# Reordering the intra-chunk score, mask and output steps of the HGRN head pipeline on VectorE and TensorE

A Trainium2 kernel in raw Bass, reviewed for correctness before it was run.

## The reference

~~~python
import jax, jax.numpy as jnp
from jax import lax
import numpy as np
D_MODEL = 1024
BATCH = 1
SEQ = 2048
DEPTH = 2
CTX_LEN = 256
GRID_W = 64
N_MIXERS = 2
HGRN_HEADS = 8
HGRN_HEAD_DIM = D_MODEL // HGRN_HEADS
HGRN_WIDTH = HGRN_HEADS * HGRN_HEAD_DIM
CHUNK = 64
POOL_WINDOWS = (2, 4, 8, 16)
POOL_WIDTH = D_MODEL
POOL_GROUPS = len(POOL_WINDOWS)
POOL_GROUP_DIM = POOL_WIDTH // POOL_GROUPS
N_HGRN_LAYERS = (DEPTH + 1) // 2
N_POOL_LAYERS = DEPTH // 2
EPS = 1e-6
kernel_name = 'hybrid_hgrn2_pool_prefix_dit'
def rmsnorm(x, w):
    xf = x.astype(jnp.float32)
    y = xf * lax.rsqrt(jnp.mean(xf * xf, axis=-1, keepdims=True) + EPS)
    return (y * w.astype(jnp.float32)).astype(x.dtype)
def _adaln(cond, w, b):
    mod = jax.nn.silu(cond) @ w + b
    return jnp.split(mod[:, None, :], 3, axis=-1)
def lower_bounds(logits):
    lg = jnp.concatenate([logits, jnp.zeros_like(logits[:1])], axis=0).astype(jnp.float32)
    p = jax.nn.softmax(lg, axis=0)
    return jnp.cumsum(p, axis=0)[: logits.shape[0]]
def _heads(a):
    b, t, _ = a.shape
    return a.reshape(b, t, HGRN_HEADS, HGRN_HEAD_DIM).transpose(0, 2, 1, 3)
def _chunk(a):
    b, h, t, d = a.shape
    return a.reshape(b, h, t // CHUNK, CHUNK, d)
def _inter_chunk_states(k_c, v_c, b_c, s0):
    b_last = b_c[:, :, :, -1]
    k_end = k_c * jnp.exp(b_last[:, :, :, None, :] - b_c)
    u = jnp.einsum('bhnck,bhncv->bhnkv', k_end, v_c)
    decay = jnp.exp(b_last)
    def step(s, inp):
        d_n, u_n = inp
        return d_n[..., None] * s + u_n, s
    s_final, s_prev = lax.scan(step, s0, (jnp.moveaxis(decay, 2, 0), jnp.moveaxis(u, 2, 0)))
    return jnp.moveaxis(s_prev, 0, 2), s_final
def gla_forward(q, k, v, log_f, s0):
    b, h, t, _ = q.shape
    q_c, k_c, v_c = _chunk(q), _chunk(k), _chunk(v)
    b_c = jnp.cumsum(_chunk(log_f), axis=3)
    s_prev, _ = _inter_chunk_states(k_c, v_c, b_c, s0)
    o_inter = jnp.einsum('bhnck,bhnkv->bhncv', q_c * jnp.exp(b_c), s_prev)
    b_mid = b_c[:, :, :, CHUNK // 2 - 1:CHUNK // 2]
    a = jnp.einsum('bhnck,bhnsk->bhncs', q_c * jnp.exp(b_c - b_mid), k_c * jnp.exp(b_mid - b_c))
    a = jnp.where(jnp.tril(jnp.ones((CHUNK, CHUNK), dtype=bool)), a, 0.0)
    o_intra = jnp.einsum('bhncs,bhnsv->bhncv', a, v_c)
    return (o_inter + o_intra).reshape(b, h, t, -1)
def gla_final_state(k, v, log_f, s0):
    k_c, v_c = _chunk(k), _chunk(v)
    b_c = jnp.cumsum(_chunk(log_f), axis=3)
    _, s_final = _inter_chunk_states(k_c, v_c, b_c, s0)
    return s_final
def _rev(a):
    return jnp.flip(a, axis=2)
def _hgrn2_gates(h, w_in, lb):
    f_f, f_b, i = jnp.split((h @ w_in[:, : 3 * HGRN_WIDTH]).astype(jnp.float32), 3, axis=-1)
    out = []
    for d, f_pre in enumerate((f_f, f_b)):
        f = lb[d] + (1.0 - lb[d]) * jax.nn.sigmoid(f_pre)
        out.append((_heads(1.0 - f), _heads(jnp.log(f))))
    return out[0], out[1], _heads(i)
def hgrn2_final_states(h, w_in, lb):
    (k_f, lf_f), (k_b, lf_b), v = _hgrn2_gates(h, w_in, lb)
    zeros = jnp.zeros(v.shape[:2] + (HGRN_HEAD_DIM, HGRN_HEAD_DIM), jnp.float32)
    s_f = gla_final_state(k_f, v, lf_f, zeros)
    s_b = gla_final_state(_rev(k_b), _rev(v), _rev(lf_b), zeros)
    return s_f, s_b
def hgrn2_mixer(h, w_in, lb, gnorm_w, w_out, s0_f, s0_b):
    bsz, t, _ = h.shape
    (k_f, lf_f), (k_b, lf_b), v = _hgrn2_gates(h, w_in, lb)
    q, z = jnp.split(h @ w_in[:, 3 * HGRN_WIDTH:], 2, axis=-1)
    q = _heads(jax.nn.silu(q).astype(jnp.float32)) * (HGRN_HEAD_DIM ** -0.5)
    o_f = gla_forward(q, k_f, v, lf_f, s0_f)
    o_b = _rev(gla_forward(_rev(q), _rev(k_b), _rev(v), _rev(lf_b), s0_b))
    o = (o_f + o_b).transpose(0, 2, 1, 3)
    o = rmsnorm(o, gnorm_w.reshape(HGRN_HEADS, HGRN_HEAD_DIM))
    o = o.reshape(bsz, t, HGRN_WIDTH).astype(h.dtype) * jax.nn.silu(z)
    return o @ w_out
def _centred_mean(u, w):
    length = u.shape[-2]
    csum = jnp.concatenate([jnp.zeros_like(u[..., :1, :]), jnp.cumsum(u, axis=-2)], axis=-2)
    t = jnp.arange(length)
    lo = jnp.clip(t - w // 2, 0, length)
    hi = jnp.clip(t - w // 2 + w, 0, length)
    s = jnp.take(csum, hi, axis=-2) - jnp.take(csum, lo, axis=-2)
    return s / (hi - lo).astype(u.dtype)[:, None]
def pool_mixer(h, rows, row_len, w_in, w_grp, scale, w_out):
    bsz, t, _ = h.shape
    u, z = jnp.split(h @ w_in, 2, axis=-1)
    ug = u.astype(jnp.float32).reshape(bsz, rows, row_len, POOL_GROUPS, POOL_GROUP_DIM)
    pooled = jnp.stack([_centred_mean(ug[..., g, :], w) for g, w in enumerate(POOL_WINDOWS)], axis=-2) - ug
    y = jnp.einsum('brwgi,gio->brwgo', pooled, w_grp).reshape(bsz, t, POOL_WIDTH) * scale
    return (y.astype(h.dtype) * jax.nn.silu(z)) @ w_out
def setup_inputs(seed: int = 0) -> dict:
    key = jax.random.key(seed)
    ks = jax.random.split(key, 18)
    d, e, g = D_MODEL, HGRN_WIDTH, POOL_GROUP_DIM
    n = jax.random.normal
    return {
        'x': n(ks[0], (BATCH, SEQ, d), jnp.float32),
        'c': n(ks[1], (BATCH, d), jnp.float32),
        'ctx': n(ks[2], (BATCH, CTX_LEN, d), jnp.float32),
        'c_ctx': n(ks[3], (d,), jnp.float32),
        'ada_w': n(ks[4], (DEPTH, d, 3 * d), jnp.float32) * (0.5 * d ** -0.5),
        'ada_b': n(ks[5], (DEPTH, 3 * d), jnp.float32) * 0.02,
        'norm_w': 1.0 + 0.05 * n(ks[6], (DEPTH, d), jnp.float32),
        'hgrn_w_in': n(ks[7], (N_HGRN_LAYERS, d, 5 * e), jnp.float32) * d ** -0.5,
        'hgrn_lb_logits': 0.1 * n(ks[8], (N_HGRN_LAYERS, 2, e), jnp.float32),
        'hgrn_gnorm_w': 1.0 + 0.05 * n(ks[9], (N_HGRN_LAYERS, e), jnp.float32),
        'hgrn_w_out': n(ks[10], (N_HGRN_LAYERS, e, d), jnp.float32) * e ** -0.5,
        'pool_w_in': n(ks[11], (N_POOL_LAYERS, d, 2 * POOL_WIDTH), jnp.float32) * d ** -0.5,
        'pool_w_grp': n(ks[12], (N_POOL_LAYERS, POOL_GROUPS, g, g), jnp.float32) * g ** -0.5,
        'pool_scale': 1.0 + 0.05 * n(ks[13], (N_POOL_LAYERS, POOL_WIDTH), jnp.float32),
        'pool_w_out': n(ks[14], (N_POOL_LAYERS, POOL_WIDTH, d), jnp.float32) * POOL_WIDTH ** -0.5,
        'final_norm_w': 1.0 + 0.05 * n(ks[15], (d,), jnp.float32),
    }
def reference(x, c, ctx, c_ctx, ada_w, ada_b, norm_w, hgrn_w_in, hgrn_lb_logits, hgrn_gnorm_w,
              hgrn_w_out, pool_w_in, pool_w_grp, pool_scale, pool_w_out, final_norm_w):
    rows = x.shape[1] // GRID_W
    lbs = lower_bounds(hgrn_lb_logits)
    h_ctx = ctx
    for i in range(DEPTH):
        is_hgrn = (i % N_MIXERS == 0)
        j = i // N_MIXERS
        ctx_update = any(l % N_MIXERS == 0 for l in range(i + 1, DEPTH))
        shift, scale, gate = _adaln(c, ada_w[i], ada_b[i])
        hx = rmsnorm(x, norm_w[i]) * (1.0 + scale) + shift
        if is_hgrn or ctx_update:
            c_shift, c_scale, c_gate = _adaln(c_ctx[None, :], ada_w[i], ada_b[i])
            hc = rmsnorm(h_ctx, norm_w[i]) * (1.0 + c_scale) + c_shift
        if is_hgrn:
            s_f, s_b = hgrn2_final_states(hc, hgrn_w_in[j], lbs[j])
            x = x + gate * hgrn2_mixer(hx, hgrn_w_in[j], lbs[j], hgrn_gnorm_w[j], hgrn_w_out[j], s_f, s_b)
            if ctx_update:
                zeros = jnp.zeros_like(s_f)
                h_ctx = h_ctx + c_gate * hgrn2_mixer(hc, hgrn_w_in[j], lbs[j], hgrn_gnorm_w[j], hgrn_w_out[j], zeros, zeros)
        else:
            x = x + gate * pool_mixer(hx, rows, GRID_W, pool_w_in[j], pool_w_grp[j], pool_scale[j], pool_w_out[j])
            if ctx_update:
                h_ctx = h_ctx + c_gate * pool_mixer(hc, 1, hc.shape[1], pool_w_in[j], pool_w_grp[j], pool_scale[j], pool_w_out[j])
    return rmsnorm(x, final_norm_w)
_drawn_inputs = setup_inputs
def setup_inputs(seed=0):
    import zlib
    import numpy as np
    out = dict(_drawn_inputs(seed))
    spreads = {}
    factors = {'ctx': 8.0,
     'c_ctx': 8.0,
     'norm_w': 3.191,
     'hgrn_lb_logits': 8.0,
     'hgrn_gnorm_w': 5.732,
     'pool_scale': 6.186}
    for name, (base, spread) in spreads.items():
        noise = np.random.default_rng([zlib.crc32(name.encode()), seed]).standard_normal(out[name].shape)
        drawn = base * np.exp(spread * noise) if base else spread * noise
        out[name] = __import__('jax').numpy.asarray(drawn.astype(out[name].dtype))
    for name, factor in factors.items():
        out[name] = (out[name] * factor).astype(out[name].dtype)
    return out
~~~

## The kernel before

This version passed the check below.

Parts that the change does not touch are left out, as marked.

~~~python
import concourse.bass as bass
from concourse import mybir
from contextlib import ExitStack
FP32 = mybir.dt.float32
FP32R = mybir.dt.float32r
BF16 = mybir.dt.bfloat16
U8 = mybir.dt.uint8
ALU = mybir.AluOpType
ACT = mybir.ActivationFunctionType
P = 128
D = 1024
KT = D // P
SEQ = 2048
CTX = 256
NCOL = CTX + SEQ
BLK = 512
NBLK = SEQ // BLK
HEADS = 8
CHUNK = 64
GRID_W = 64
WINDOWS = (2, 4, 8, 16)
EPS = 1e-6
CLAMP = 2.0 ** 60
R_ADAB, R_NORM, R_GN, R_LB, R_PS, R_C, R_CC, R_ALL = 0, 48, 64, 72, 88, 96, 104, 112
GROUPS = ([("v", "c")] + [("v", b) for b in range(NBLK)] + [("q", b) for b in range(NBLK)]
# ... lines 26 to 28 left out
NG = len(GROUPS)
SLICES = ["v", "q", "f", "b", "z"]
W_COL = {"f": 0, "b": 1, "v": 2, "q": 3, "z": 4}
NS = len(SLICES)
NHALF = 2 * NS
F0 = 9
X0 = 5
NV = 5
NX = NG - X0
NF = 10
NA = 8
LAST_OF = {k: max(i for i, g in enumerate(GROUPS) if g[0] == k) for k in SLICES}
assert NG == 23 and NX == 18
NLATE = 16
LCOL = 4 * D // NLATE
# ... lines 44 to 50 left out
NCHAIN = chain_steps(NF - 1)
def lat(fi):
    return None if fi in (0, 5) else (fi - 1 if fi < 5 else fi - 2)
CUTS = {0: [(0, 3), (0, 4)], 5: [(0, 5), (0, 6)], 9: [(0, 7), (0, 8)],
        14: [(0, 9), (1, 0)], 19: [(1, 1), (1, 2)]}
RING = 5
def hybrid_kernel(nc, x, ctx, ada_w, ada_late, vecs, w_in, w_out, pool_w_in, pool_w_grp, pool_w_out,
                  final_w, ident_in, mask_in, inv_in, out):
    x1_d = nc.dram_tensor("x1_scratch", (SEQ, D), FP32, kind="Internal").ap()
    gt_d = nc.dram_tensor("gated_scratch", (D, SEQ), FP32, kind="Internal").ap()
    gy_d = nc.dram_tensor("pooled_scratch", (D, SEQ), FP32, kind="Internal").ap()
    gate_d = nc.dram_tensor("gate_scratch", (32, P), FP32, kind="Internal").ap()
    es = ExitStack()
    with es:
# ... lines 65 to 80 left out
        def sem(name):
            return es.enter_context(nc.semaphore(name))
        bank = [es.enter_context(nc.psum_tensor(f"bank{i}", [P, BLK], FP32)) for i in range(8)]
        PJ0, PJ1, TB, AB, U0, U1, OB, MB = range(8)
        MROW = (U0, OB, MB, PJ1)
# ... lines 86 to 234 left out
        NTL = SEQ // P
# ... lines 236 to 314 left out
        def _(sp):
# ... lines 316 to 353 left out
            load_gated(sp, 0, 0)
            sp.wait_ge(s["o_done"], NA * HEADS)
            sp.wait_ge(s["og_mul"], NBLK * HEADS)
            sp.wait_ge(s["gate_out"], 16)
# ... lines 358 to 402 left out
            sp.dma_start(gateb[:, :], gate_d[3 * KT:4 * KT, :].rearrange("(a k) n -> a (k n)", a=1).to_broadcast([P, D])
                         ).then_inc(s["gate_in"], 16)
            sp.dma_start(fwb[:, :], final_w.to_broadcast([P, D])).then_inc(s["fw_in"], 16)
            sp.wait_ge(s["gy_ready"], 32)
            for i in range(NTL):
# ... lines 408 to 419 left out
        def _(pool):
# ... lines 421 to 438 left out
            def head(h, first, last):
                for st in range(NG):
                    if first and st == NV:
                        pool.wait_ge(s["hf_ready"], KT * len(GT0))
                        for i in range(4):
                            pool.memset(am[:, i, :, :], 0.0).then_inc(s["zero_done"], 1)
                    fi = st - (F0 + 2)
                    if 0 <= fi < NF and lat(fi) is not None:
# ... lines 447 to 490 left out
        def _(act):
# ... lines 492 to 515 left out
            def head(h, first, last):
                for st in range(NG):
# ... lines 518 to 536 left out
                    if 0 <= fi < NF:
# ... lines 538 to 541 left out
                        need(act, "scanned", NF, h, fi + 1)
                        mid = bc[:, :, CHUNK // 2 - 1] if fwd else bc[:, ::-1, CHUNK // 2]
                        act.activation(em[:, 0:n], mid, ACT.Exp).then_inc(s["small"], 1)
                        need(act, "centred", NF, h, fi + 1)
                        need(act, "small", NF, h, fi + 1)
                        act.activation(xa[:, p, 0:n * CHUNK], xb[:, p, 0:n * CHUNK], ACT.Exp).then_inc(s["e1_ready"], 1)
                        act.activation(kexp(p, n), xb[:, p, 0:n * CHUNK], ACT.Exp, scale=-1.0).then_inc(s["e_ready"], 1)
                    if X0 <= st < NG:
                        xi = st - X0
# ... lines 551 to 557 left out
                        if kind in "fb":
                            fi = st - F0
                            need(act, "f_ready", NF, h, fi + 1)
                            act.activation(xb[:, p, 0:w], xa[:, p, 0:w], ACT.Ln).then_inc(s["lf_ready"], 1)
                    fi = st - (F0 + 2)
                    if 0 <= fi < NF:
                        n = 2 if fi in (0, 5) else 4
                        need(act, "kt_tr", NF, h, fi + 1)
                        need(act, "u_done", NF, h, fi - 1)
                        act.activation(k_tok[:, fi % 2, 0:n, :],
                                       bank[TB][:, 0:n * P].rearrange("p (a b) -> p a b", b=P),
                                       ACT.Copy).then_inc(s["kt_ready"], 1)
                    if last and st == 20:
                        act.wait_ge(s["late_row"], 1)
                        act.dma_start(gate_d, grow[:, :]).then_inc(s["gate_out"], 16)
                    fi = st - (F0 + 4)
                    if 1 <= fi < 5:
                        b = GROUPS[F0 + fi][1]
                        need(act, "o_done", NA, h, fi)
                        need(act, f"og_out{b}", 16, h, 0)
                        act.activation(o_t[:, b, :], bank[OB][:, :], ACT.Copy).then_inc(s["o_read"], 1)
                    if st in (0, 2) and not first:
                        store_gated(act, h, -2 if st == 0 else -1)
                    if st >= F0 + 12:
                        store_gated(act, h, st - (F0 + 12))
                    bi = st - (F0 + 10)
                    if 0 <= bi < NBLK:
                        b = NBLK - 1 - bi
                        need(act, "o_read", NA, h, 4 + bi + 1)
                        for j in range(4):
                            if j >= 2:
# ... lines 589 to 603 left out
            def kexp(p, n):
                return xb[:, p, 0:n * CHUNK]
            heads(act, head)
            store_gated(act, HEADS, -2)
# ... lines 608 to 615 left out
            def round_weights(layer, ks):
                for k in ks:
                    act.wait_ge(s[f"wo_in{k // 2}"], 16 * (layer + 1))
                    act.activation(wo_hi[layer][:, k, :], wo_raw(layer, k), ACT.Copy).then_inc(s["wo_cut"], 1)
            act.wait_ge(s["o_done"], NA * HEADS)
            round_weights(0, range(3))
            round_tile(0, 0)
            round_weights(0, range(3, KT))
            store_gated(act, HEADS, -1)
            for i in range(NTL + 1):
# ... lines 626 to 634 left out
                if i >= 1:
                    n = i - 1
                    for k in range(KT):
                        if k % 4 == 0:
                            act.wait_ge(s["tr1_done"], 2 * n + k // 4 + 1)
                        if k == 0 and n >= 2:
                            act.wait_ge(s["h1_ready"], 2 * (n - 1))
                        mod = act.activation(hf1[:, n % 2, k, :], bank[TB + k // 4][:, k % 4 * P:(k % 4 + 1) * P],
# ... lines 643 to 679 left out
        def _(dve):
# ... lines 681 to 687 left out
            step(dve.memset(reset[:, :], 1.0))
            step(dve.memset(reset[:, 0:BLK:CHUNK], 0.0))
            dve.wait_ge(s["const_in"], 32)
            step(dve.tensor_copy(mask[:, :, :], maskf[:, :, :]))
            dve.wait_ge(s["set_pe"], 1)
            dve.tensor_copy(vcol[:, :], bank[TB][:, 0:R_ALL]).then_inc(s["set_dve"], 1)
            dve.wait_ge(s["set_dve"], 1)
            step(dve.tensor_scalar(lbt[:, 0, :], vcol[:, R_LB:R_LB + 16], 0.0, None, ALU.max))
            dve.tensor_tensor(lbt[:, 1, :], vcol[:, R_LB:R_LB + 16], lbt[:, 0, :], ALU.subtract
                              ).then_inc(s["set_dve"], 1)
            dve.wait_ge(s["set_act"], 1)
            step(dve.tensor_scalar(sil[:, 1, :], sil[:, 0, :], 1.0, None, ALU.add))
            step(dve.reciprocal(sil[:, 2, :], sil[:, 1, :]))
            step(dve.tensor_tensor(sil[:, 0, :], sil[:, 2, :], vcol[:, R_C:R_C + 16], ALU.mult))
# ... lines 702 to 732 left out
            def normalise(t):
                dve.wait_ge(s["nrm_act"], 3 * (t + 1))
                dve.tensor_scalar(xt0[:, t % 8, :], xt0[:, t % 8, :], rstd[:, 0, t:t + 1], None,
                                  ALU.mult).then_inc(s["xn0"], 1)
            def split_first(g):
                t0, nt = GT0[g]
                w, col = nt * P, t0 * P
                for k in range(KT):
# ... lines 741 to 744 left out
                    dve.tensor_tensor(h_lo[:, k, col:col + w], hf0[:, n % 2, 0:w],
                                      h_hi[:, k, col:col + w].bitcast(FP32), ALU.subtract
                                      ).then_inc(s["hf_ready"], 1)
                    if k % 2 and g + 1 < len(GT0):
                        normalise(GT0[g + 1][0] + k // 2)
            for t in range(2):
                normalise(t)
            split_first(0)
            def head(h, first, last):
# ... lines 754 to 756 left out
                for st in range(NG):
                    if first and st < NBLK:
                        split_first(st + 1)
                    if first and st == F0:
                        dve.wait_ge(s["zero_done"], 4)
                    if st == L0 + NLATE:
                        need(dve, "late_mm", NLATE, h, NLATE)
                        need(dve, "late_sum", 1, h, 1)
                        dve.tensor_tensor(late[:, :], late[:, :], bank[MB][:, 0:4 * KT], ALU.add
                                          ).then_inc(s["late_sum"], 1)
                    if last and st == L0 + NLATE + 1:
                        dve.wait_ge(s["late_tr"], 1)
                        dve.tensor_copy(grow[:, :], bank[MB][0:4 * KT, 0:P]).then_inc(s["late_row"], 1)
                    if st == 0 and not first:
                        normalise_out(h, -1)
                    if st >= F0 + 11:
                        normalise_out(h, st - (F0 + 11))
                    if st == 2:
                        need(dve, "og_ready", NBLK, h, 0)
                        dve.tensor_copy(hg[:, :], head_tab[:, bass.ds(h, 1), 5]).then_inc(s["head_vec"], 1)
                    if 1 <= st <= NV:
# ... lines 778 to 780 left out
                        need(dve, "v_tr", NV, h, j + 1)
                        dve.tensor_copy(v_tok[:, t0:t0 + nt, :],
                                        bank[TB][:, 0:nt * P].rearrange("p (a b) -> p a b", b=P)
                                        ).then_inc(s["v_ready"], 1)
                    if st == 1 and not first:
                        gate_out(h, -1)
                    fb = st - 1 - F0
                    if 0 <= fb < NF:
                        p = (fb + 4) % 2
                        fwd = fb < 5
                        nch = 4 if fb in (0, 5) else 8
                        a3 = xa[:, p, 0:nch * CHUNK].rearrange("p (c t) -> p c t", t=CHUNK)
                        b3 = xb[:, p, 0:nch * CHUNK].rearrange("p (c t) -> p c t", t=CHUNK)
                        mid = CHUNK // 2 - 1 if fwd else CHUNK // 2
                        need(dve, "scanned", NF, h, fb + 1)
                        dve.tensor_tensor(b3, a3, a3[:, :, mid:mid + 1].to_broadcast([P, nch, CHUNK]),
                                          ALU.subtract).then_inc(s["centred"], 1)
                    if X0 <= st < NG:
# ... lines 799 to 802 left out
                        need(dve, "proj_read", NG, h, st + 1)
                        dve.tensor_scalar(xa[:, px, 0:w], xa[:, px, 0:w], CLAMP, None, ALU.min
                                          ).then_inc(s["clamped"], 1)
                    if 0 <= fb < NF:
                        need(dve, "e_ready", NF, h, fb + 1)
                        last_t = CHUNK - 1 if fwd else 0
                        e1l = a3[:, :, last_t] if fwd else a3[:, ::-1, last_t]
                        dve.tensor_copy(ge[:, fb, 1:1 + nch], e1l).then_inc(s["gates_x"], 1)
                        if fb not in (4, 9):
                            dve.tensor_copy(ge[:, fb + 1, 0:1], e1l[:, nch - 1:nch]).then_inc(s["gates_x"], 1)
                        cnt = sum(1 if i in (4, 9) else 2 for i in range(fb + 1))
                        need(dve, "gates_x", 18, h, cnt)
                        a = 1 if fb in (0, 5) else 0
                        dve.tensor_tensor(cv[:, fb, a:nch], em[:, a:nch], ge[:, fb, a:nch], ALU.mult
                                          ).then_inc(s["cv_ready"], 1)
                        if lat(fb) is not None:
                            ai = lat(fb)
                            b = GROUPS[st - 1][1]
                            need(dve, "q2_ready", NA, h, ai - 1)
                            dve.tensor_tensor(qp[:, ai % 2, :], q_t[:, b, :], xa[:, p, :], ALU.mult
                                              ).then_inc(s["qp_ready"], 1)
                        need(dve, "k_ready", NF, h, fb + 1)
                        dve.tensor_tensor(kp[:, fb % 2, 0:nch * CHUNK], kp[:, fb % 2, 0:nch * CHUNK],
                                          xb[:, p, 0:nch * CHUNK], ALU.mult).then_inc(s["x_done"], 1)
                    if X0 <= st < NG:
                        need(dve, "sg_ready", NX, h, xi + 1)
                        if kind == "q":
                            dve.scalar_tensor_tensor(q_t[:, blk, :], xb[:, px, :], float(P) ** -0.5,
                                                     xa[:, px, :], ALU.mult, ALU.mult).then_inc(s["x_done"], 1)
                        elif kind == "z":
                            dve.tensor_tensor(q_t[:, blk, :], xb[:, px, :], xa[:, px, :], ALU.mult
                                              ).then_inc(s["x_done"], 1)
                        else:
                            fi = st - F0
                            o = 0 if kind == "f" else 2
                            dve.tensor_scalar(xa[:, px, 0:w], xa[:, px, 0:w], hv[:, o + 1:o + 2],
                                              hv[:, o:o + 1], ALU.mult, ALU.add).then_inc(s["f_ready"], 1)
                            need(dve, "f_ready", NF, h, fi + 1)
                            need(dve, "kt_tr", NF, h, fi - 1)
                            if fi >= 3:
                                need(dve, "a_done", NA, h, sum(lat(i) is not None for i in range(fi - 1)))
                            dve.tensor_scalar(kp[:, fi % 2, 0:w], xa[:, px, 0:w], -1.0, 1.0,
                                              ALU.mult, ALU.add).then_inc(s["k_ready"], 1)
                            need(dve, "k_ready", NF, h, fi + 1)
                            need(dve, "lf_ready", NF, h, fi + 1)
                            logs, sums = xb[:, px, 0:w], xa[:, px, 0:w]
                            if kind == "b":
                                logs, sums = logs[:, ::-1], sums[:, ::-1]
                            dve.tensor_tensor_scan(sums, reset[:, 0:w], logs, 0.0, ALU.mult, ALU.add
                                                   ).then_inc(s["scanned"], 1)
                    fi = st - (F0 + 4)
                    if fi >= 6:
                        ai = lat(fi)
                        b = GROUPS[F0 + fi][1]
                        need(dve, "o_done", NA, h, ai + 1)
                        dve.tensor_tensor(o_t[:, b, :], bank[OB][:, :], o_t[:, b, :], ALU.add
                                          ).then_inc(s["o_read"], 1)
                    fi = st - (F0 + 3)
                    if 0 <= fi < NF:
                        need(dve, "u_done", NF, h, fi + 1)
                        need(dve, "cv_ready", NF, h, fi + 1)
                        c0 = chain_steps(fi - 1) if fi else 0
                        nch = 4 if lat(fi) is None else 8
                        at = -4 if lat(fi) is None else 8 * lat(fi)
                        for n in range(nch):
                            c = n if fi < 5 else nch - 1 - n
                            u = bank[U0 + c % 2][:, (c // 2) * P:(c // 2 + 1) * P]
                            if n == nch - 1 and fi < NF - 1 and lat(fi + 1) is not None:
                                need(dve, "a_done", NA, h, lat(fi + 1) + 1)
                                need(dve, "o_done", NA, h, lat(fi + 1) - 1)
                            need(dve, "w_step", NCHAIN, h, c0 + n)
                            if lat(fi) is None and n == 0:
                                dve.tensor_copy(w_st[:, (at + 1) % 16, :], u).then_inc(s["w_step"], 1)
                            else:
                                dve.scalar_tensor_tensor(w_st[:, (at + n + 1) % 16, :],
                                                         w_st[:, (at + n) % 16, :], cv[:, fi, n:n + 1],
                                                         u, ALU.mult, ALU.add).then_inc(s["w_step"], 1)
                    fi = st - (F0 + 2)
                    if 0 <= fi < NF and lat(fi) is not None:
                        ai = lat(fi)
                        d = 0 if ai < 4 else 1
                        dve.copy_predicated(am[:, 2 * d + ai % 2, :, :],
                                            mask[:, d:d + 1, :].to_broadcast([P, 4, P]),
                                            bank[AB][:, :].rearrange("p (a b) -> p a b", b=P)
                                            ).then_inc(s["a_masked"], 1)
                    if st >= F0 + 11:
                        gate_out(h, st - (F0 + 11))
            def normalise_out(h, bi):
                b = (NBLK - 1 - bi) % NBLK
                need(dve, "rs_ready", NBLK, h, bi + 1)
                o = o_t[:, b, :].rearrange("p (a b) -> p a b", b=P)
                dve.tensor_tensor(o, o, hrs[:, :].unsqueeze(2).to_broadcast([P, 4, P]), ALU.mult
                                  ).then_inc(s["og_mul"], 1)
            def gate_out(h, bi):
                b = (NBLK - 1 - bi) % NBLK
                need(dve, "o_tr", NBLK, h, bi + 1)
                need(dve, "head_vec", 2, h, 0 if bi < 0 else 2)
                need(dve, "x_done", NX, h, NX - NBLK + bi + 1 if bi >= 0 else 0)
                dve.scalar_tensor_tensor(o_t[:, b, :], bank[MB][:, :], hg[:, 0:1], q_t[:, b, :],
                                         ALU.mult, ALU.mult).then_inc(s["og_ready"], 1)
            heads(dve, head)
            normalise_out(HEADS, -1)
            dve.wait_ge(s["late_sum"], HEADS + 1)
            step(dve.tensor_copy(gadd[:, 2, :], late[:, KT:2 * KT]))
            dve.scalar_tensor_tensor(gmul[:, 2, :], late[:, 2 * KT:3 * KT], 1.0, vcol[:, R_NORM + KT:R_NORM + 2 * KT],
                                     ALU.add, ALU.mult).then_inc(s["set_dve"], 1)
            def rest_weights(layer, ks):
                for k in ks:
                    dve.wait_ge(s["wo_cut"], KT * layer + k + 1)
                    dve.tensor_tensor(wo_lo[layer][:, k, :], wo_raw(layer, k),
                                      wo_hi[layer][:, k, :].bitcast(FP32), ALU.subtract).then_inc(s["wo_ready"], 1)
            def rest_tile(layer, i):
                n = NTL * layer + i
                dve.wait_ge(s["ohi_ready"], n + 1)
                dve.tensor_tensor(og_lo[:, i % 2, :, :], og[:, i % 2, :, :], og_hi[:, i % 2, :, :].bitcast(FP32),
                                  ALU.subtract).then_inc(s["olo_ready"], 1)
            def add_residual(layer, i):
                n = NTL * layer + i
                dve.wait_ge(s["y_done"], n + 1)
                for j in range(2):
                    y = bank[(PJ0 if i % 2 == 0 else OB) + j]
                    c = slice(j * BLK, (j + 1) * BLK)
                    dve.tensor_tensor(xn[:, i % 2, c], y[:, :], gateb[:, c], ALU.mult).then_inc(s["yg_ready"], 1)
                dve.wait_ge(s[f"xr_in{i % 3}"], 16 * (layer * len(range(i % 3, NTL, 3)) + i // 3 + 1))
# ... lines 927 to 935 left out
            for i in range(NTL + 1):
                if i + 1 < NTL:
                    rest_tile(0, i + 1)
                if i < NTL:
# ... lines 940 to 942 left out
                    dve.wait_ge(s["nrm_act"], 3 * (NT0 + i + 1))
                    dve.tensor_scalar(xn[:, i % 2, :], xr[:, i % 3, :], rstd[:, 1, i:i + 1], None,
                                      ALU.mult).then_inc(s["xn_ready"], 1)
                if i >= 1:
# ... lines 947 to 961 left out
            def pool_group(g, w):
                for st in range(4 * NBLK):
                    sl, b = st // NBLK, NBLK - 1 - st % NBLK
                    if sl < 2:
# ... lines 966 to 976 left out
                        link(dve.tensor_tensor(tgt, cur[:, :, 8 - w // 2:8 - w // 2 + GRID_W],
                                               inv[:, g:g + 1, :].to_broadcast([P, 8, GRID_W]), ALU.mult))
                        if g >= 2:
                            dve.wait_ge(s[f"gy_out{NBLK * (g % 2) + b}"], 16 * 2 * (g // 2))
# ... lines 981 to 984 left out
                    else:
                        n = st - 8
                        o = sl - 2
                        if n < NBLK:
                            for oo in range(2):
                                dve.wait_ge(s["y_mm"], 8 * g + 2 * n + 2)
                                dve.tensor_scalar(py[:, g % 2, oo, b, :], bank[U0 + oo][:, :],
                                                  vcol[:, R_PS + 2 * g + oo:R_PS + 2 * g + oo + 1], None,
                                                  ALU.mult).then_inc(s["y_read"], 1)
                        dve.wait_ge(s["proj_read"], HEADS * NG + 16 * g + st + 1)
                        dve.tensor_scalar(pxa[:, n % 2, :], pxa[:, n % 2, :], CLAMP, None, ALU.min
                                          ).then_inc(s["pclamped"], 1)
                        dve.wait_ge(s["psg_ready"], 8 * g + n + 1)
# ... lines 998 to 1018 left out
        def _(pe):
            def wide_parts(out_ap, hi, lo, m_hi, start):
                pe.matmul(out_ap, hi, m_hi, start=start, stop=False)
                pe.matmul(out_ap, lo, m_hi, start=False, stop=False)
            def narrow_part(out_ap, bf, m_lo, stop):
                return pe.matmul(out_ap, bf, m_lo, start=False, stop=stop)
            pe.wait_ge(s["vec_in"], 16)
            pe.wait_ge(s["const_in"], 32)
            pe.transpose(bank[TB][:, 0:R_ALL], vrow[:, :], ident[0:R_ALL, 0:R_ALL]).then_inc(s["set_pe"], 1)
            pe.wait_ge(s["set_dve"], 3)
            for n in range(2 * KT):
                k, half = n // 2, n % 2
                pe.wait_ge(s["alo_ready"], n + 1)
                for part in (ada_hi, ada_lo):
                    for i in range(2):
                        last = pe.matmul(bank[MROW[2 * half + i]][0:4, :], sil4[:, k, :],
                                         part[:, n % 4, i * BLK:(i + 1) * BLK], start=(k == 0 and part is ada_hi),
                                         stop=(k == KT - 1 and part is ada_lo), skip_group_check=True)
                last.then_inc(s["mod_done"], 1)
            pe.wait_ge(s["mrow_act"], 2)
            pe.wait_ge(s["mrow_dve"], 2)
            for j in range(2 * KT):
                last = pe.matmul(bank[TB][:, 2 * j:2 * j + 2], mrow[:, j // KT, j % KT * P:(j % KT + 1) * P],
                                 sel[:, :], start=(j == 0), stop=True, skip_group_check=True)
            last.then_inc(s["set_pe"], 1)
            def transposes(n0, ks, tiles, src, done, ready, ready_sem, hf_sem, banks):
# ... lines 1045 to 1053 left out
            def transpose_first(g, ks):
                t0, nt = GT0[g]
                transposes(KT * g, ks, range(t0, t0 + nt), xt0, s["tr_done"], t0 + nt, s["xn0"], s["h_mod"],
                           (AB, U1))
            transpose_first(0, range(KT))
            def project(h, st, first):
# ... lines 1060 to 1066 left out
                for k in range(KT):
                    if first and st < len(GT0):
                        if st + 1 < len(GT0):
                            transpose_first(st + 1, [k])
# ... lines 1071 to 1078 left out
                b = (NBLK - 1 - bi) % NBLK
                need(pe, "og_mul", NBLK, h, bi + 1)
                need(pe, "og_ready", NBLK, h, bi)
                for j in range(4):
                    last = pe.transpose(bank[MB][:, j * P:(j + 1) * P], o_t[:, b, j * P:(j + 1) * P], ident[:, :])
                last.then_inc(s["o_tr"], 1)
            def head(h, first, last_head):
                for st in range(NG):
                    project(h, st, first)
                    if 1 <= st <= NV:
                        j = st - 1
                        nt = 2 if j == 0 else 4
                        need(pe, "proj_read", NG, h, st)
                        need(pe, "v_ready", NV, h, j)
                        for i in range(nt):
                            last = pe.transpose(bank[TB][:, i * P:(i + 1) * P], v_t[:, i * P:(i + 1) * P],
                                                ident[:, :])
                        last.then_inc(s["v_tr"], 1)
                    if L0 <= st < L0 + NLATE:
                        i = st - L0
                        if i == 0:
                            need(pe, "head_vec", 2, h, 1)
                            need(pe, "og_ready", NBLK, h, 0)
                        need(pe, "late_in", 16 * NLATE, h, 16 * (i + 1))
                        for j in range(LCOL // P):
                            c = i * (LCOL // P) + j
                            last = pe.matmul(bank[MB][:, c:c + 1], ada1[:, j * P:(j + 1) * P], hv[:, 4:5],
                                             start=(c == 0), stop=True, skip_group_check=True)
                        last.then_inc(s["late_mm"], 1)
                    fi = st - (F0 + 2)
                    if 0 <= fi < NF:
                        need(pe, "x_done", NX, h, fi + 5)
                        if fi == 0:
                            need(pe, "v_ready", NV, h, NV)
                        need(pe, "kt_ready", NF, h, fi)
                        for j in range(2 if lat(fi) is None else 4):
                            last = pe.transpose(bank[TB][:, j * P:(j + 1) * P], kp[:, fi % 2, j * P:(j + 1) * P],
                                                ident[:, :])
                        last.then_inc(s["kt_tr"], 1)
                    fi = st - (F0 + 4)
                    if 0 <= fi < NF and lat(fi) is not None:
                        ai = lat(fi)
                        b = GROUPS[F0 + fi][1]
                        d = 0 if ai < 4 else 1
                        need(pe, "q2_ready", NA, h, ai + 1)
                        need(pe, "w_step", NCHAIN, h, chain_steps(fi) - 1)
                        need(pe, "o_read", NA, h, ai)
                        o = bank[OB]
                        for n in range(8):
                            c = n if d == 0 else 7 - n
                            r = slice(c % 2 * CHUNK, (c % 2 + 1) * CHUNK)
                            pe.matmul(o[r, c // 2 * P:(c // 2 + 1) * P], q2[:, ai % 2, c * CHUNK:(c + 1) * CHUNK],
                                      w_st[:, (8 * ai + n) % 16, :], start=(n < 2), stop=False,
                                      skip_group_check=True)
                        need(pe, "a_masked", NA, h, ai + 1)
                        for j in range(4):
                            last = pe.matmul(o[:, j * P:(j + 1) * P], am[:, 2 * d + ai % 2, j, :],
                                             v_tok[:, 2 + 4 * b + j, :], start=False, stop=True,
                                             skip_group_check=True)
                        last.then_inc(s["o_done"], 1)
                    fi = st - (F0 + 3)
                    if 0 <= fi < NF:
                        ctxb = lat(fi) is None
                        n = 2 if ctxb else 4
                        t0 = 0 if ctxb else 2 + 4 * GROUPS[F0 + fi][1]
                        need(pe, "kt_ready", NF, h, fi + 1)
                        need(pe, "w_step", NCHAIN, h, chain_steps(fi - 1) if fi else 0)
                        for j in range(n):
                            for half in range(2):
                                r = slice(half * CHUNK, (half + 1) * CHUNK)
                                last = pe.matmul(bank[U0 + half][:, j * P:(j + 1) * P], k_tok[r, fi % 2, j, :],
                                                 v_tok[r, t0 + j, :], start=(j == 0), stop=True,
                                                 skip_group_check=True)
                        last.then_inc(s["u_done"], 1)
                    fi = st - (F0 + 2)
                    if 0 <= fi < NF:
                        if lat(fi) is not None:
                            ai = lat(fi)
                            need(pe, "a_masked", NA, h, ai)
                            for j in range(4):
                                last = pe.matmul(bank[AB][:, j * P:(j + 1) * P], kp[:, fi % 2, j * P:(j + 1) * P],
                                                 qp[:, ai % 2, j * P:(j + 1) * P], start=(j == 0), stop=True,
                                                 skip_group_check=True)
                            last.then_inc(s["a_done"], 1)
                    if st == 1 and not first:
                        turn_out(h, -1)
                    if last_head and st == L0 + NLATE:
                        pe.wait_ge(s["late_sum"], HEADS + 1)
                        pe.transpose(bank[MB][0:4 * KT, 0:P], late[:, :], ident[:, :]).then_inc(s["late_tr"], 1)
                    if st == F0 + 11:
                        if last_head:
                            pe.wait_ge(s["late_row"], 1)
                        else:
                            need(pe, "late_sum", 1, h, 2)
                    if st >= F0 + 11:
                        turn_out(h, st - (F0 + 11))
            heads(pe, head)
            turn_out(HEADS, -1)
            def out_proj(layer, i):
                n = NTL * layer + i
                pe.wait_ge(s["olo_ready"], n + 1)
                if n >= 2:
                    pe.wait_ge(s["yg_ready"], 2 * (n - 1))
                for k in range(KT):
                    if i == 0:
                        pe.wait_ge(s["wo_ready"], KT * layer + k + 1)
                    for j in range(2):
                        c = slice(j * BLK, (j + 1) * BLK)
                        wide_parts(bank[(PJ0 if i % 2 == 0 else OB) + j][:, :], og_hi[:, i % 2, k, :],
                                   og_lo[:, i % 2, k, :], wo_hi[layer][:, k, c], k == 0)
                bf_ready(pe, layer, i)
                for k in range(KT):
                    for j in range(2):
                        c = slice(j * BLK, (j + 1) * BLK)
                        last = narrow_part(bank[(PJ0 if i % 2 == 0 else OB) + j][:, :], og_bf[:, i % 2, k, :],
                                           wo_lo[layer][:, k, c], k == KT - 1)
                last.then_inc(s["y_done"], 1)
            for i in range(NTL + 1):
                if i < NTL:
                    out_proj(0, i)
                if i >= 1:
                    n = i - 1
                    pe.wait_ge(s["xn_ready"], n + 1)
# ... lines 1202 to 1209 left out
            with pe.Fori(0, 2) as pair:
                for par in range(2):
                    g = 2 * pair + par
                    for st in range(4 * NBLK + 1):
                        if st < 4 * NBLK:
                            sl, b = st // NBLK, NBLK - 1 - st % NBLK
                            if st % NBLK == 0:
                                pe.wait_ge(s["pw_cut"], g * 8 + 2 * sl + 2)
                            if par == 0 and st < NBLK:
                                pe.wait_ge(s["h1_ready"], 8 * (st + 1))
                            pe.wait_ge(s["proj_read"], HEADS * NG + g * 16 + max(st - 1, 0))
# ... lines 1221 to 1246 left out
def kernel(**inputs):
# ... lines 1248 to 1253 left out
    key, query = _np.meshgrid(_np.arange(P), _np.arange(P), indexing="ij")
    same = key // CHUNK == query // CHUNK
    mask = _np.stack([same & (key <= query), same & (key >= query)], axis=1).astype(_np.float32)
    t = _np.arange(GRID_W)
    inv = _np.stack([1.0 / (_np.minimum(t - w // 2 + w, GRID_W) - _np.maximum(t - w // 2, 0))
                     for w in WINDOWS]).astype(_np.float32)
    host = [
# ... lines 1261 to 1273 left out
        ("ident", _np.eye(P, dtype=_np.float32)),
        ("mask", mask),
        ("inv", inv),
    ]
    nc = _bacc.Bacc("TRN2", target_bir_lowering=False, num_devices=1)
    arrays, args = {}, []
    for name, v in host:
        v = _np.ascontiguousarray(v)
        arrays[f"in_{name}"] = v
        args.append(nc.dram_tensor(f"in_{name}", v.shape, _mybir.dt.from_np(v.dtype), kind="ExternalInput").ap())
    args.append(nc.dram_tensor("out_0", (SEQ, D), FP32, kind="ExternalOutput").ap())
# ... lines 1285 to 1288 left out
~~~

## The change

The change shortens the dependency path of the masked intra-chunk scores in each head step. TensorE now forms the score matrix in `bank[AB]` directly after the key transposes, and VectorE masks it into `am` before the long state chain instead of after it. The output group in `bank[OB]` then opens with the intra-chunk product, which is ready early. The inter-chunk products that need `q2` and the chain states are accumulated on top, so TensorE has work while the chain finishes.

~~~diff
--- before.py
+++ after.py
@@ -849,8 +849,16 @@
                             if kind == "b":
                                 logs, sums = logs[:, ::-1], sums[:, ::-1]
                             dve.tensor_tensor_scan(sums, reset[:, 0:w], logs, 0.0, ALU.mult, ALU.add
                                                    ).then_inc(s["scanned"], 1)
+                    fi = st - (F0 + 2)
+                    if 0 <= fi < NF and lat(fi) is not None:
+                        ai = lat(fi)
+                        d = 0 if ai < 4 else 1
+                        dve.copy_predicated(am[:, 2 * d + ai % 2, :, :],
+                                            mask[:, d:d + 1, :].to_broadcast([P, 4, P]),
+                                            bank[AB][:, :].rearrange("p (a b) -> p a b", b=P)
+                                            ).then_inc(s["a_masked"], 1)
                     fi = st - (F0 + 4)
                     if fi >= 6:
                         ai = lat(fi)
                         b = GROUPS[F0 + fi][1]
@@ -876,16 +884,8 @@
                             else:
                                 dve.scalar_tensor_tensor(w_st[:, (at + n + 1) % 16, :],
                                                          w_st[:, (at + n) % 16, :], cv[:, fi, n:n + 1],
                                                          u, ALU.mult, ALU.add).then_inc(s["w_step"], 1)
-                    fi = st - (F0 + 2)
-                    if 0 <= fi < NF and lat(fi) is not None:
-                        ai = lat(fi)
-                        d = 0 if ai < 4 else 1
-                        dve.copy_predicated(am[:, 2 * d + ai % 2, :, :],
-                                            mask[:, d:d + 1, :].to_broadcast([P, 4, P]),
-                                            bank[AB][:, :].rearrange("p (a b) -> p a b", b=P)
-                                            ).then_inc(s["a_masked"], 1)
                     if st >= F0 + 11:
                         gate_out(h, st - (F0 + 11))
             def normalise_out(h, bi):
                 b = (NBLK - 1 - bi) % NBLK
@@ -1114,27 +1114,36 @@
                         for j in range(2 if lat(fi) is None else 4):
                             last = pe.transpose(bank[TB][:, j * P:(j + 1) * P], kp[:, fi % 2, j * P:(j + 1) * P],
                                                 ident[:, :])
                         last.then_inc(s["kt_tr"], 1)
+                        if lat(fi) is not None:
+                            ai = lat(fi)
+                            need(pe, "a_masked", NA, h, ai)
+                            for j in range(4):
+                                last = pe.matmul(bank[AB][:, j * P:(j + 1) * P], kp[:, fi % 2, j * P:(j + 1) * P],
+                                                 qp[:, ai % 2, j * P:(j + 1) * P], start=(j == 0), stop=True,
+                                                 skip_group_check=True)
+                            last.then_inc(s["a_done"], 1)
                     fi = st - (F0 + 4)
                     if 0 <= fi < NF and lat(fi) is not None:
                         ai = lat(fi)
                         b = GROUPS[F0 + fi][1]
                         d = 0 if ai < 4 else 1
+                        need(pe, "a_masked", NA, h, ai + 1)
+                        need(pe, "o_read", NA, h, ai)
+                        o = bank[OB]
+                        for j in range(4):
+                            pe.matmul(o[:, j * P:(j + 1) * P], am[:, 2 * d + ai % 2, j, :],
+                                      v_tok[:, 2 + 4 * b + j, :], start=(j == 0), stop=False,
+                                      skip_group_check=True)
                         need(pe, "q2_ready", NA, h, ai + 1)
                         need(pe, "w_step", NCHAIN, h, chain_steps(fi) - 1)
-                        need(pe, "o_read", NA, h, ai)
-                        o = bank[OB]
                         for n in range(8):
                             c = n if d == 0 else 7 - n
                             r = slice(c % 2 * CHUNK, (c % 2 + 1) * CHUNK)
-                            pe.matmul(o[r, c // 2 * P:(c // 2 + 1) * P], q2[:, ai % 2, c * CHUNK:(c + 1) * CHUNK],
-                                      w_st[:, (8 * ai + n) % 16, :], start=(n < 2), stop=False,
-                                      skip_group_check=True)
-                        need(pe, "a_masked", NA, h, ai + 1)
-                        for j in range(4):
-                            last = pe.matmul(o[:, j * P:(j + 1) * P], am[:, 2 * d + ai % 2, j, :],
-                                             v_tok[:, 2 + 4 * b + j, :], start=False, stop=True,
+                            last = pe.matmul(o[r, c // 2 * P:(c // 2 + 1) * P],
+                                             q2[:, ai % 2, c * CHUNK:(c + 1) * CHUNK],
+                                             w_st[:, (8 * ai + n) % 16, :], start=False, stop=True,
                                              skip_group_check=True)
                         last.then_inc(s["o_done"], 1)
                     fi = st - (F0 + 3)
                     if 0 <= fi < NF:
@@ -1149,18 +1158,8 @@
                                 last = pe.matmul(bank[U0 + half][:, j * P:(j + 1) * P], k_tok[r, fi % 2, j, :],
                                                  v_tok[r, t0 + j, :], start=(j == 0), stop=True,
                                                  skip_group_check=True)
                         last.then_inc(s["u_done"], 1)
-                    fi = st - (F0 + 2)
-                    if 0 <= fi < NF:
-                        if lat(fi) is not None:
-                            ai = lat(fi)
-                            need(pe, "a_masked", NA, h, ai)
-                            for j in range(4):
-                                last = pe.matmul(bank[AB][:, j * P:(j + 1) * P], kp[:, fi % 2, j * P:(j + 1) * P],
-                                                 qp[:, ai % 2, j * P:(j + 1) * P], start=(j == 0), stop=True,
-                                                 skip_group_check=True)
-                            last.then_inc(s["a_done"], 1)
                     if st == 1 and not first:
                         turn_out(h, -1)
                     if last_head and st == L0 + NLATE:
                         pe.wait_ge(s["late_sum"], HEADS + 1)
~~~

## The check

The check is the build for the chip, then a run in the instruction-level simulator with its race detector on. The run must end, and the outputs must be finite and agree with the reference within bounds. The ways it can end:

A. it passes
B. a data race: two accesses to the same memory (SBUF, PSUM or DRAM) that nothing orders, a PSUM bank conflict among them
C. a semaphore race: a wait that different increments can meet, or an increment or clear that is not ordered with a wait and can change what the wait sees
D. deadlock or hang: instructions wait on each other for ever, whether the build finds the cycle, the simulator stops, or the run times out
E. NaN or inf turns up in an output or on the way
F. wrong values: finite, but they differ from the reference by more than the check allows
G. a read of memory that was never written or still holds another tile's data, or an access out of bounds
H. the build refuses the kernel: no space, an operand or instruction that the hardware rules do not allow, or a check of the builder such as low-precision accumulation
I. the chip stops the program with an error

## The review, before the run

**`am`, least trusted.** VectorE writes `am[:, 2 * d + ai % 2, :, :]` in `copy_predicated`. TensorE reads it in the output block, whose completion posts `o_done`. There are two slots per direction, so the mask write for `ai` must follow output `ai-2`.

The only explicit guard is `need(dve, "o_done", NA, h, lat(fi + 1) - 1)`. It sits inside the state chain, before its last link. The mask used to follow that chain and now precedes it.

Take `ai = 2` (`fi = 3`, `st = 14`), slot 0:
- The last reader is output `ai = 0` (`fi = 1`), which TensorE runs at `st = F0 + 4 + 1 = 14`, the same step.
- By that point VectorE's largest `o_done` wait is the one in the `st = 13` chain, `lat(2) - 1 = 0`. One is needed.
- The `a_done` wait for `kp` reuse asks for 3 at `st = 14`. On TensorE, score matmul 2 now comes before the output block, so `a_done >= 3` says nothing about output 0. In the old order the output came first, so `a_done` covered it too.
- The `q2_ready` wait for `fb = 4` asks for 2, which needs no output 0. The `lf_ready` wait is met by ScalarE before its own `o_done` wait in that step.

Nothing therefore orders VectorE's write of `am` slot 0 after TensorE's read of it. The same hole occurs for `ai = 3`, 6 and 7, in every head.

**`bank[AB]`.** TensorE writes the scores and posts `a_done`; the mask reads them. The mask block has no wait of its own. It relied on `need(dve, "a_done", NA, h, lat(fi + 1) + 1)` in the chain, which now comes later.

For `st <= 18` another wait happens to cover it. The f/b block waits for `sum(lat(i) is not None for i in range(fi - 1))` with its `fi = st - F0`. That range ends at the mask's `fi`, so the count is exactly `ai + 1`.

At `st = 19` and `st = 20` (`fi = 8, 9`, `ai = 6, 7`) the group kind is `z`, and that branch does not run:
- At `st = 19` the last `a_done` value seen is 6 from `st = 18`, and 7 is needed.
- At `st = 20` it is 7 from the `st = 19` chain, and 8 is needed.
- `proj_read` and `sg_ready` for those steps follow only `project`, which TensorE issues before the scores.

VectorE can therefore read the bank before or during the write. This is a same-bank TensorE/VectorE overlap, and possibly stale scores.

**Checked and found safe.**
- `bank[AB]` rewrite: `need(pe, "a_masked", NA, h, ai)` still precedes the score matmuls.
- Score inputs: `x_done >= fi + 5` covers `kp`, and `qp` is issued before it on VectorE, as before.
- `kp` and `qp` reuse: the f/b block's `a_done` and `kt_tr` waits are unchanged.
- `bank[OB]` accumulation: the first intra matmul has `start=(j == 0)` and covers all 128 partitions, so it clears the bank's written bits in all four quadrants. Tiles 1 to 3 overwrite, and all eight inter matmuls add. This agrees with the PSUM Partial Sum Buffer page of the Trainium skill.
- `bank[OB]` reuse: `need(pe, "o_read", NA, h, ai)` was moved ahead of the new first write.
- `w_st` and `q2` reuse: `o_done` is still posted after the last inter matmul.
- Semaphore counts: `a_done`, `a_masked` and `o_done` each still rise by 8 per head, with the same producers.
- Deadlock: no wait was added. Output `ai` needs its mask from VectorE two steps back. Scores need only the previous mask. The chain's `a_done` and `o_done` waits point at TensorE work whose inputs come from earlier VectorE steps.
- Shapes and dtypes are unchanged. `zero_done` still precedes the first mask.

The race detector should stop at the `am` overwrite in the first head. If it somehow tolerates that, the missing `a_done` order at `st = 19` remains.

Chances: A 4%, B 87%, C 2%, D 2%, E 0.5%, F 3%, G 1%, H 0.3%, I 0.2%.
Forecast: B.

## The result

The version failed with a data race.

~~~text
RaceCondition: Single-core race (core 0)
WRITE(am_78) without proper synchronization with prior op READ(am_78) which is PE instruction #668, but this WRITE is only synchronized with PE instructions through #667.
Prior Instruction I-7832 :  PE Matmult wait:S[a_masked]>=1 out=[dt.float32@bank6_set:[[512, 128], [1, 128]]] in=[dt.float32@v_tok_69_set+256:[[2304, 128], [1, 128]], dt.float32@am_78_set:[[2048, 128], [1, 128]]] start_tensor_calc=True stop_tensor_calc=False tile_size=(128, 128) tile_position=(0, 0) 
Current Instruction I-4253 : DVE CopyPredicated out=[dt.float32@am_78_set:[[2048, 128], [1, 512]]] in=[dt.uint8@mask_50_set:[[256, 128], [0, 4], [1, 128]], dt.float32@bank3_set:[[512, 128], [1, 512]]]  update:S[a_masked]++1
~~~

## The repair

A later version passed the same check. Against the failing version:

~~~diff
--- before.py
+++ after.py
@@ -205,19 +205,19 @@
         upad = place("upad", [P, 2, 8, 80], FP32)
         dd = place("dd", [P, 2, 8, 80], FP32)
         def pw(which, m):
             a, b = {"hi": (pw_hi_a, pw_hi_b), "lo": (pw_lo_a, pw_lo_b), "bf": (pw_bf_a, pw_bf_b)}[which]
             return a[:, m, :, :] if m < 2 else b[:, m - 2, :, :]
         s = {}
         for n in """const_in vec_in set_pe set_act set_dve mod_done ahi_ready alo_ready mrow_act mrow_dve tr_done
                     hf_ready h_ready w_cut w_part proj_done proj_read v_tr v_ready clamped ln1p sg_ready f_ready
                     k_ready lf_ready scanned centred e1_ready e_ready gates_x small x_done kt_tr kt_ready a_done
-                    a_masked u_done w_step q2_ready o_done o_read sq_ready o_tr rs_ln rs_ready og_mul og_ready
+                    a_masked am_read u_done w_step q2_ready o_done o_read sq_ready o_tr rs_ln rs_ready og_mul og_ready
                     late_mm late_sum late_tr late_row gate_out gate_in late_in ohi_ready olo_ready obf_ready
                     obf0_ready yg_ready wo_cut wo_ready y_done x1_ready nrm_act xn_ready tr1_done hf1_ready
                     h1_ready pw_cut pw_part pl_chain p_ready y_mm y_read pclamped pln1p psg_ready gy_ready inv_in
                     fw_in zero_done fin_act head_vec c1_chain xn0 gy_mul0 h1_hi_ready cv_ready qp_ready h_mod""".split():
             s[n] = sem(n)
         for n, slots in (("ada_in", KT), ("x_in", 8), ("raw_in", 2), ("og_out", NBLK), ("ot_in", 2), ("xr_in", 3),
                          ("x1_out", 3), ("praw_in", 2), ("wgrp_in", 2), ("gy_out", 2 * NBLK), ("wo_in", 4), ("out_done", 3)):
             for i in range(slots):
                 s[f"{n}{i}"] = sem(f"{n}{i}")
@@ -848,18 +848,20 @@
                             logs, sums = xb[:, px, 0:w], xa[:, px, 0:w]
                             if kind == "b":
                                 logs, sums = logs[:, ::-1], sums[:, ::-1]
                             dve.tensor_tensor_scan(sums, reset[:, 0:w], logs, 0.0, ALU.mult, ALU.add
                                                    ).then_inc(s["scanned"], 1)
                     fi = st - (F0 + 2)
                     if 0 <= fi < NF and lat(fi) is not None:
                         ai = lat(fi)
                         d = 0 if ai < 4 else 1
+                        need(dve, "a_done", NA, h, ai + 1)
+                        need(dve, "am_read", NA, h, ai - 1)
                         dve.copy_predicated(am[:, 2 * d + ai % 2, :, :],
                                             mask[:, d:d + 1, :].to_broadcast([P, 4, P]),
                                             bank[AB][:, :].rearrange("p (a b) -> p a b", b=P)
                                             ).then_inc(s["a_masked"], 1)
                     fi = st - (F0 + 4)
                     if fi >= 6:
                         ai = lat(fi)
                         b = GROUPS[F0 + fi][1]
                         need(dve, "o_done", NA, h, ai + 1)
@@ -1126,21 +1128,22 @@
                     fi = st - (F0 + 4)
                     if 0 <= fi < NF and lat(fi) is not None:
                         ai = lat(fi)
                         b = GROUPS[F0 + fi][1]
                         d = 0 if ai < 4 else 1
                         need(pe, "a_masked", NA, h, ai + 1)
                         need(pe, "o_read", NA, h, ai)
                         o = bank[OB]
                         for j in range(4):
-                            pe.matmul(o[:, j * P:(j + 1) * P], am[:, 2 * d + ai % 2, j, :],
-                                      v_tok[:, 2 + 4 * b + j, :], start=(j == 0), stop=False,
-                                      skip_group_check=True)
+                            last = pe.matmul(o[:, j * P:(j + 1) * P], am[:, 2 * d + ai % 2, j, :],
+                                             v_tok[:, 2 + 4 * b + j, :], start=(j == 0), stop=False,
+                                             skip_group_check=True)
+                        last.then_inc(s["am_read"], 1)
                         need(pe, "q2_ready", NA, h, ai + 1)
                         need(pe, "w_step", NCHAIN, h, chain_steps(fi) - 1)
                         for n in range(8):
                             c = n if d == 0 else 7 - n
                             r = slice(c % 2 * CHUNK, (c % 2 + 1) * CHUNK)
                             last = pe.matmul(o[r, c // 2 * P:(c // 2 + 1) * P],
                                              q2[:, ai % 2, c * CHUNK:(c + 1) * CHUNK],
                                              w_st[:, (8 * ai + n) % 16, :], start=False, stop=True,
                                              skip_group_check=True)
~~~

## Which parts matter

Each of these was run through the same check:

- only the part of the repair at lines 214 to 214 (from `a_masked u_done w_step q2_ready o_done o_read sq_ready o_tr rs_ln rs_r`) of the failing version: failed with a data race, as before
- the repair without its part at lines 857 to 857 (from `dve.copy_predicated(am[:, 2 * d + ai % 2, :, :],`) of the failing version: failed with a data race, as before
- the repair without its part at lines 1135 to 1137 (from `pe.matmul(o[:, j * P:(j + 1) * P], am[:, 2 * d + ai % 2, j, :],`) of the failing version: deadlocked ("DeadlockException: Deadlock detected! / simulate(): machine quiescent with 23 timeline(s) still parked — deadlock: /   core 0 I-1954: parked on SemWait { wait: SyncWait { sync_type: semaphore, id: 126, ant_name: Some("centred"), wait_mode: sem_ge_imm, wait_value: Some(6), wait_reg: None }, receive_overhead_ns: 4 }")

## Why

**Where the message points.** The reported read is `in=` `am_78` at offset 0 into `bank6` (`OB`), with `wait:S[a_masked]>=1`, `start_tensor_calc=True` and `v_tok` at +256. The code gives `v_tok[:, 2 + 4 * b + j, :]`, and 256 is tile 2, so `b = 0` and `j = 0`. The wait `ai + 1 = 1` gives `ai = 0`, head 0. This is the first intra matmul of output 0.

The reported write is a `CopyPredicated` into the same slot 0 with mask 0, so `d = 0` and `ai` is 0 or 2. Mask 0 is what the read waited for. A later head's mask 0 would follow `o_done` waits in head 0 that already cover output 0. The write is therefore mask 2.

**How the order was lost.** Mask 2 runs at `st = F0 + 2 + 3 = 14`. Output 0 runs on TensorE at `st = F0 + 4 + 1 = 14` too.

In the old code VectorE ran the chain first. There `fi = 2`, so `need(dve, "o_done", NA, h, lat(fi + 1) - 1)` asked for 1, which is output 0 done. TensorE also issued output 0 before score 2, so `a_done >= 3` covered it a second time.

The change removed both covers. The mask now precedes the chain, and score 2 now precedes output 0. What VectorE still holds is the f/b block's `a_done` wait, which at `st = 14` sums `range(4)` to 3. That is the last score matmul of `ai = 2`, the instruction just before output 0 on TensorE. The tool's "through #667" against read #668 fits this exactly.

**What the repair does.** `last.then_inc(s["am_read"], 1)` posts after the fourth intra matmul. `need(dve, "am_read", NA, h, ai - 1)` makes mask 2 wait for 1, which is output 0's reads. Matmuls complete in program order, so one increment covers all four. This is a real order, not a silenced check, and it does not wait for the inter products as `o_done` would.

The part runs agree:
- The semaphore name alone leaves the race.
- Without the two waits the race remains, although `am_read` is posted.
- Without the post, VectorE stops at mask 2. Masks 0 and 1 ask for at most 0, while mask 2 asks for 1, which no instruction gives.

In that last run the parked `centred` wait for 6 follows from the stop. VectorE posts `centred` for `fb = 0..4` by `st = 14`, ahead of that step's mask. The sixth post belongs to `st = 15`, behind the stuck mask. The printed code has ScalarE waiting on `centred` at `fi = 5`. This is a missing increment, not a cycle.

**What is not settled.** `need(dve, "a_done", NA, h, ai + 1)` is not what cures the reported race, because that write already had `a_done >= 3`. In the failing version `a_done` is unguarded at `st = 19` and `st = 20`: the group kind there is `z`, the f/b wait is skipped, and VectorE has seen only 6 and 7 where 7 and 8 are needed. In the repair `am_read` already covers this. At those steps TensorE issues scores 6 and 7 before outputs 4 and 5, whose intra matmuls post the counts that masks 6 and 7 wait for. At the earlier steps the f/b wait covers it. By the code, then, the added `a_done` wait states the dependency directly but is redundant beside `am_read`. The two waits were removed only together, so neither was tested alone. Using `o_done >= ai - 1` in place of `am_read` was not run.

## On a chip

It could do harm: the engines are ordered only by semaphores (the Trainium skill's Architecture page), so a late TensorE read would take scores of `ai = 2` as those of `ai = 0` and give wrong sums without an error. At `st = 14` VectorE still has the `kp` write and the scan to do after its `a_done` wait, so TensorE may usually win; no timing was shown. The unguarded `bank[AB]` read at `st = 19`, not demonstrated by a run, could overlap TensorE's write and raise the collision error that the PSUM page describes.

## The review in hindsight

The review was right in letter, place and trip. The deciding step was to list every wait VectorE had passed before mask 2 and ask what each still proves under the new TensorE order: "On TensorE, score matmul 2 now comes before the output block, so `a_done >= 3` says nothing about output 0." The tool's "only synchronized with PE instructions through #667" is that same statement in instruction numbers.

It also saw that the waits in the state chain had been guarding the mask by position, and it counted the second hole, `a_done` at `st = 19` and `st = 20`. The repair adds a wait for each, though by the code `am_read` alone orders both at those two steps. The run stopped at the first hole, so the second rests on the code alone. No real flaw shows in the printed review.

## What to carry to other kernels

When a block moves up past another, list the waits it used to inherit from the block it passed, and check each of its reads and overwrites against the waits that remain. When the producer engine is reordered too, work out again what each semaphore value proves: an `a_done` that once followed the output block came to precede it, with its count unchanged. Each rewrite of a ring slot must be ordered after the slot's last reader; a wait on a semaphore which that reader posts states this directly and does not depend on where other blocks stand. A wait added without its increment only turns the race into a deadlock, as the part run showed.
